# A change to a kernel

A Trainium2 kernel in raw Bass. Each change is traced through the code before it is run; then its result is given, and at the end why.

## The inputs

From the reference program:

~~~python
D_MODEL = 1024
BATCH = 1
SEQ = 512
DEPTH = 2
DEC_BATCH = 8
DEC_SEQ = 4
PAST_LEN = 4096
PAGE_SIZE = 128
MIX_WIDTH = D_MODEL
H_GLA = 4
DV_GLA = (MIX_WIDTH // 2) // H_GLA
DK_GLA = DV_GLA // 2
GATE_RANK = 16
GATE_TEMP = 16.0
H_RET = 4
DK_RET = (MIX_WIDTH // 2) // H_RET
DV_RET = DK_RET
D_FF = ((8 * D_MODEL // 3 + 127) // 128) * 128
CHUNK = 64
ROPE_BASE = 10000.0
EPS = 1e-6
PROJ_SIZES = (H_GLA * DK_GLA, H_GLA * DK_GLA, H_GLA * DV_GLA, H_GLA * DV_GLA, GATE_RANK,
              H_RET * DK_RET, H_RET * DK_RET, H_RET * DV_RET, H_RET * DV_RET)
PROJ_COLS = sum(PROJ_SIZES)
kernel_name = "hymba_gla_retnet_macaron_step"
_drawn_inputs = setup_inputs
def setup_inputs(seed: int = 0) -> dict:
    key = jax.random.key(seed)
    ks = jax.random.split(key, 16)
    f = jnp.float32
    nrm = lambda k, shape, s: jax.random.normal(k, shape, f) * s
    return {
        "x_prompt": nrm(ks[0], (BATCH, SEQ, D_MODEL), 1.0),
        "x_sample": nrm(ks[1], (DEC_BATCH, DEC_SEQ, D_MODEL), 1.0),
        "state_gla": nrm(ks[2], (DEPTH, DEC_BATCH, H_GLA, DK_GLA, DV_GLA), 2.0),
        "state_ret": nrm(ks[3], (DEPTH, DEC_BATCH, H_RET, DK_RET, DV_RET), 2.0),
        "norm_g": 1.0 + nrm(ks[4], (DEPTH, 6, D_MODEL), 0.05),
        "w1_gu": nrm(ks[5], (DEPTH, D_MODEL, 2 * D_FF), D_MODEL ** -0.5),
        "w1_down": nrm(ks[6], (DEPTH, D_FF, D_MODEL), D_FF ** -0.5),
        "w2_gu": nrm(ks[7], (DEPTH, D_MODEL, 2 * D_FF), D_MODEL ** -0.5),
        "w2_down": nrm(ks[8], (DEPTH, D_FF, D_MODEL), D_FF ** -0.5),
        "w_in": nrm(ks[9], (DEPTH, D_MODEL, PROJ_COLS), D_MODEL ** -0.5),
        "w_a2": nrm(ks[10], (DEPTH, GATE_RANK, H_GLA * DK_GLA), GATE_RANK ** -0.5),
        "b_a": nrm(ks[11], (DEPTH, H_GLA * DK_GLA), 0.1),
        "gn_gla": 1.0 + nrm(ks[12], (DEPTH, H_GLA * DV_GLA), 0.05),
        "gn_ret": 1.0 + nrm(ks[13], (DEPTH, H_RET * DV_RET), 0.05),
        "w_out": nrm(ks[14], (DEPTH, MIX_WIDTH, D_MODEL), MIX_WIDTH ** -0.5),
    }
def setup_inputs(seed=0):
    import zlib
    import numpy as np
    out = dict(_drawn_inputs(seed))
    spreads = {}
    factors = {}
    for name, (base, spread) in spreads.items():
        noise = np.random.default_rng([zlib.crc32(name.encode()), seed]).standard_normal(out[name].shape)
        drawn = base * np.exp(spread * noise) if base else spread * noise
        out[name] = __import__('jax').numpy.asarray(drawn.astype(out[name].dtype))
    for name, factor in factors.items():
        out[name] = (out[name] * factor).astype(out[name].dtype)
    return out
~~~

## The kernel

This version passes the check below. Parts that the changes do not touch are left out, as marked.

~~~python
from contextlib import ExitStack
import concourse.bass as bass
from concourse import mybir
F32 = mybir.dt.float32
F32R = mybir.dt.float32r
U8 = mybir.dt.uint8
ALU = mybir.AluOpType
ACT = mybir.ActivationFunctionType
# ... lines 9 to 14 stand in the diff
UNIT_KT = 8
CH = 128
LEVELS = (64, 32, 16, 8, 4, 2, 1)
X_PARTS = 4
class Signal:
    def __init__(self, sem, per_layer):
        self.sem, self.per = sem, per_layer
# ... lines 22 to 31 left out
def trunk_kernel(nc, x_prompt, x_sample, state_gla, state_ret, norm_g, w1_gu, w1_down, w2_gu, w2_down,
                 w_in, w_a2, b_a, gn_gla, gn_ret, w_out, consts, masks,
                 y_prompt, y_sample, gla_p, ret_p, gla_s, ret_s, gammas):
    DEPTH, NS, HG, DKG, DV = state_gla.shape
    HR, DKR = state_ret.shape[2:4]
    TP, D = x_prompt.shape[1:]
    DS = x_sample.shape[1]
    TS = NS * DS
    T = TP + TS
    HALF = T // 2
    KD = D // P
    FF = w1_down.shape[1]
    KF = FF // P
    GR = w_a2.shape[1]
    NCH = TP // CH
    HA = HG + HR
# ... lines 48 to 54 stand in the diff
    V_RET = V_GLA + DEPTH * HG
    V_BA = V_RET + DEPTH * HR
    NV = V_BA + DEPTH * QT
    GLA_V = 2 * HG * DKG
    GLA_G = GLA_V + HG * DV
    A_LO = GLA_G + HG * DV
    RET_Q = A_LO + GR
    RET_K = RET_Q + HR * DKR
    RET_V = RET_K + HR * DKR
    RET_G = RET_V + HR * DV
    IN_GROUPS = (("qk_a", 0), ("q_r", RET_Q), ("k_r", RET_K), ("v_a", GLA_V), ("v_r", RET_V),
# ... lines 66 to 75 stand in the diff
    STEPS = ["q", "k"] + list(range(NL))
    STEP_SLOTS = [6, 8, 10, 12, 14, 15, 16, 17, 18, 19]
# ... lines 78 to 82 left out
    DIAG_SLOT = STEP_SLOTS[-1] + 1
    ROT0 = 1 + UNITS
# ... lines 85 to 91 stand in the diff
                  ("rest of out", S), ("back", S))
    HALF_STEPS = {"out": ("squares", "root"), "scores": ("scores", "state")}
    TAIL_HALF_STEPS = (("back", 0), ("squares", 1), ("turn", 2), ("root", 1), ("scores", 2), ("back", 1), ("state", 2),
# ... lines 95 to 100 stand in the diff
    BACK_BANKS = ((2, 3), (5, 7), (1, 3), (5, 7), (1, 3))
    UPDATE_ORDER = tuple(range(HG, HA)) + tuple(range(HG))
    with ExitStack() as ctx:
        def sb(name, shape, dt=F32):
            return ctx.enter_context(nc.sbuf_tensor(name, shape, dt))
        def sem(name):
            return ctx.enter_context(nc.semaphore(name))
        def sig(name, per_layer):
            return Signal(sem(name), per_layer)
# ... lines 110 to 119 left out
        cst = sb("cst", [P, consts.shape[1]])
# ... lines 121 to 123 left out
        sq = sb("sq", [P, 2, T])
        tmp = sb("tmp", [P, 2, T])
        vecs = sb("vecs", [P, NV])
# ... lines 127 to 132 stand in the diff
            ("ret_state", [P, HR, NS, DV], F32), ("gla_state", [P, QT, NS, DV], F32),
            ("v_tok_s", [TS, HA, P], F32), ("k_tok_s", [TS, HR * P + QT * P], F32))
        sb("xs_place", [P, 2 * KD * T])
        h_hi, h_lo = overlay(("h_hi", [P, KF, T], F32R), ("h_lo", [P, KF, T], F32R))
        x_tok, vec_rows, mask_rows = overlay(("x_tok", [P, NCH + 1, D], F32), ("vec_rows", [P, P], F32),
                                             ("mask_rows", [P, masks.shape[1]], F32))
        y_tok, = overlay(("y_tok", [P, NCH + 1, D], F32))
        (qk_a, b_cum, e_buf, k_lvl, _, q_dec, k_dec, v_t, g_t, q_r, k_r, a_gla, a_gla_s, a_ret_s,
         w_a2_sb) = overlay(
# ... lines 142 to 146 left out
            ("g_t", [P, HA, T], F32),
# ... lines 148 to 154 stand in the diff
            ("a_ret", [P, HR, CH], F32),
            ("s_gla", [P, 2, QT, DV], F32), ("s_ret", [P, 2, HR, DV], F32),
# ... lines 157 to 168 left out
        ps = ctx.enter_context(nc.psum_tensor("ps", [P, 8, 512], F32))
        def pair(i):
            return ps[:, 2 * i:2 * i + 2, 0:HALF]
        def halves(ap):
            return ap.rearrange("p (a t) -> p a t", a=2)
# ... lines 174 to 176 left out
        ident, ones, eps = c("ident"), c("ones"), c("eps")
        cos, sin = c("cos"), c("sin")
        def gain(l, n, k):
            return vecs[:, bass.ds(l * (NN * KD) + (n * KD + k), 1)]
# ... lines 181 to 187 stand in the diff
        hi_split = sem("hi_split")
# ... lines 189 to 195 stand in the diff
        y_sq, y_read = sig("y_sq", 3 * KD), sig("y_read", 3 * KD)
        acc_step = sig("acc_step", 3 * (KD - 2))
        post_sum, post_log, post_ready = sig("post_sum", 3), sig("post_log", 3), sig("post_ready", 3)
        x_ready = sig("x_ready", 3 * KD)
# ... lines 200 to 203 left out
        in_read = sig("in_read", NIN)
# ... lines 205 to 211 left out
        NSTEP = NCH + 1
        turned, v_tok_ready, k_tok_ready = sig("turned", NSTEP), sig("v_tok_ready", NSTEP), sig("k_tok_ready", NSTEP)
        qd_ready, q_zeroed, q_masked = sig("qd_ready", NCH - 1), sig("q_zeroed", 1), sig("q_masked", 1)
# ... lines 215 to 221 stand in the diff
        oh_ready, ol_ready = sig("oh_ready", HA), sig("ol_ready", HA)
# ... lines 223 to 227 left out
        def wait(eng, signal, l, i):
            eng.wait_ge(signal.sem, signal.at(l, i))
# ... lines 230 to 233 left out
        UNIT_ORDER = tuple((u, half) for u in range(UNITS) for half in range(2))
        PAIR_ORDER = ((0, 0), (1, 0), (0, 1), (1, 1)) + UNIT_ORDER[4:]
# ... lines 236 to 243 stand in the diff
            eng.wait_ge(loaded, LOADS)
        YD = KD // 2
        W = YD * P
# ... lines 247 to 263 stand in the diff
                    .then_inc(x_loaded[i], 16)
            def unit(g, u, rows, kt):
                sp.wait_ge(split_ready[split_slot(u, 1)], 2 * g + (u // 2 + 1))
                sp.sem_inc(units_issued, 1)
                sp.dma_start(raw[:, u, 0:kt, :], rows.rearrange("(k p) m -> p k m", p=P)).then_inc(raw_ready[u], 16)
            def k_parts(g, w, l, cols, kts):
                k0 = 0
                for u in range(UNITS):
                    unit(g, u, w[l, k0 * P:(k0 + kts[u]) * P, cols], kts[u])
                    k0 += kts[u]
            def ffn(l, f, w_gu, w_down):
                with sp.Fori(0, UP_GROUPS) as i:
                    for u in range(UNITS):
                        unit(l * GROUPS + UP[f] + i, u, w_gu[l, :, bass.ds(i * (2 * P) + (u // 2 * P + u % 2 * FF), P)], KD)
                with sp.Fori(0, DOWN_GROUPS) as m:
# ... lines 279 to 288 stand in the diff
                ffn(l, 1, w2_gu, w2_down)
            y_rows, y_parts = y_prompt[0].rearrange("(c p) d -> p c d", p=P), NCH // 2
            for sem_, n, dst, src in ((y_copied, NCH, y_rows[:, :, 0:W], y_tok[:, 0:NCH, 0:W]),
# ... lines 292 to 294 left out
                sp.wait_ge(sem_, n)
                sp.dma_start(dst, src).then_inc(stored, 16)
            sp.wait_ge(y_copied, NCH + y_parts + 1)
# ... lines 298 to 301 left out
        def _(pool):
# ... lines 303 to 305 left out
            def group(g, kts, order=UNIT_ORDER):
                for i, (u, half) in enumerate(order):
                    _, k0, n = half_units(kts[u])[half]
                    s = split_slot(u, half)
                    pool.wait_ge(hi_split, g * (2 * UNITS) + (i + 1))
                    pool.tensor_tensor(w_lo[:, s, 0:n, :], raw[:, u, k0:k0 + n, :], w_hi[:, s, 0:n, :].bitcast(F32),
                                       ALU.subtract).then_inc(split_ready[s], 1)
# ... lines 313 to 329 left out
            with pool.Fori(0, DEPTH) as l:
                for f in range(2):
                    group(l * GROUPS + UP[f], FULL_KT, PAIR_ORDER)
                    with pool.Fori(1, UP_GROUPS) as i:
                        group(l * GROUPS + UP[f] + i, FULL_KT)
# ... lines 335 to 343 stand in the diff
        @block.tensor
        def _(pe):
            for s in range(SPLIT_SLOTS):
                pe.sem_inc(split_used[s], 1)
            def wait_split(g, u, half):
                pe.wait_ge(split_ready[split_slot(u, half)], 2 * g + (u // 2 + 3))
            def products(s, k, hi, lo, kx, bank, start, stop):
                for n, (w, v) in enumerate(((w_hi, hi), (w_hi, lo), (w_lo, hi))):
                    for a in range(2):
                        mm = pe.matmul(ps[:, bank + a, 0:HALF], w[:, s, k, :], v[:, kx, a * HALF:(a + 1) * HALF],
                                       start=(start and n == 0), stop=(stop and n == 2))
                return mm
            def unit(g, u, kt, hi, lo, k0, bank, first, last, before_k=None):
                for half, h0, n in half_units(kt):
                    s = split_slot(u, half)
                    wait_split(g, u, half)
                    for k in range(n):
                        if before_k:
                            before_k(k0 + h0 + k)
                        mm = products(s, k, hi, lo, k0 + h0 + k, bank, first and h0 + k == 0, last and h0 + k == kt - 1)
                    mm.then_inc(split_used[s], 1)
            def keep_clock_up(n):
                for _ in range(n):
                    pe.matmul(ps[:, 6, 0:2 * P], ones, cst[:, 0:2 * P], start=True, stop=True)
            def pre_stats(l, q):
                wait(pe, xsq_step, l, q * (KD - 1) + KD - 2)
# ... lines 370 to 393 stand in the diff
                unit(g0, 3, KD, xs_hi, xs_lo, 0, 6, True, True)
                with pe.Fori(1, UP_GROUPS) as i:
                    for par in range(2):
                        pe.wait_ge(up_scaled.sem, l * up_scaled.per + i * 2 + (f * KF + par - 1))
                        up_chunk(g0 + i, par)
                wait(pe, up_scaled, l, f * KF + KF - 2)
                def down_tile(m, par, before_k=None):
                    k0 = 0
                    for u in range(UNITS):
                        unit(l * GROUPS + DOWN[f] + m, u, DOWN_KT[u], h_hi, h_lo, k0, 2 * par, u == 0, u == UNITS - 1,
                             before_k=before_k)
                        k0 += DOWN_KT[u]
                down_tile(0, 0, before_k=lambda k: wait(pe, h_ready, l, f * KF + k))
                down_tile(1, 1)
                with pe.Fori(1, DOWN_GROUPS // 2) as i:
                    for par in range(2):
                        pe.wait_ge(y_read.sem, l * y_read.per + i * 2 + (2 * f * KD + par - 1))
                        down_tile(i * 2 + par, par)
                post_stats(l, 2 * f)
            def post_stats(l, q):
# ... lines 414 to 417 left out
                for a in range(2):
                    mm = pe.matmul(ps[:, 4 + a, 0:HALF], ones, sq[:, (KD - 1) % 2, a * HALF:(a + 1) * HALF], start=False,
                                   stop=True)
                mm.then_inc(post_sum.sem, 1)
# ... lines 422 to 438 stand in the diff
                wait(pe, prod_ready, l, 2 + n)
# ... lines 440 to 443 left out
                for c_ in range(NCH):
                    for hh in range(QT):
                        at = (c_ % 2 * QT + hh) * CH
                        mm = pe.matmul(ps[:, 4 + 2 * (n % 2) + c_ // 2, at:at + CH].rearrange("p (a t) -> p a t", a=2),
# ... lines 448 to 595 left out
            def out_projection(l):
                for m in range(KD):
                    if m >= 2:
                        wait(pe, y_read, l, KD + m - 2)
                    unit(l * GROUPS + (WOUT + m // UNITS), m % UNITS, KD, o_hi, o_lo, 0, 2 * (m % 2), True, True,
                         before_k=(lambda k: wait(pe, ol_ready, l, k)) if m == 0 else None)
# ... lines 602 to 605 left out
            pe.wait_ge(loaded, LOADS)
            pe.transpose(ps[:, 5, 0:NV], vec_rows[0:NV, :], ident[0:NV, 0:NV]).then_inc(vec_turned, 1)
            for d in range(KD):
                mm = pe.transpose(ps[:, 4, d * TS:(d + 1) * TS], x_tok[0:TS, NCH, d * P:(d + 1) * P], ident[0:TS, 0:TS])
            mm.then_inc(x_turned, 1)
# ... lines 611 to 632 stand in the diff
                        n = SCORE_SLOT[t]
# ... lines 634 to 645 left out
            for d in range(KD):
                pe.wait_ge(x_ready.sem, DEPTH * x_ready.per + (X0 - KD + d + 1))
                for c_ in range(NCH):
                    mm = pe.transpose(ps[:, 2 * c_ + d // YD, d % YD * P:(d % YD + 1) * P],
                                      x[:, d, c_ * P:(c_ + 1) * P], ident)
                if d % YD == YD - 1:
                    mm.then_inc(y_turned, 1)
            pe.wait_ge(y_copied, 2)
            for d in range(KD):
                mm = pe.transpose(ps[0:TS, 2 * (d // YD), d % YD * P:(d % YD + 1) * P], x[:, d, TP:T], ident)
# ... lines 656 to 664 stand in the diff
                wait(act, log_sig, l, q)
                act.activation(dst, dst, ACT.Exp, scale=-0.5).then_inc(ready_sig.sem, 1)
            def split_high(g, u, kts, halves_of=(0, 1)):
                for half in halves_of:
                    if half == 0:
                        act.wait_ge(raw_ready[u], g * 16 + 16)
                    _, k0, n = half_units(kts[u])[half]
                    s = split_slot(u, half)
                    act.wait_ge(split_used[s], 2 * g + (u // 2 + 1))
# ... lines 674 to 699 stand in the diff
                for par in range(2):
                    at = l * gate_scaled.per + i * 2 + (f * KF + par + 1)
                    act.wait_ge(gate_scaled.sem, at)
                    act.activation(tmp[:, 0, :], tmp[:, 0, :], ACT.Silu).then_inc(gate_silu.sem, 1)
                    act.wait_ge(h_prod.sem, at)
                    act.activation(h_hi[:, bass.ds(i * 2 + par, 1), :], tmp[:, 0:1, :], ACT.Copy).then_inc(hh_ready.sem, 1)
# ... lines 706 to 737 stand in the diff
                    if m >= 2:
                        wait(act, acc_step, l, q * (KD - 2) + max(m - 2, 1) - 1)
                    act.activation(halves(sq[:, m % 2, :]), pair(m % 2), ACT.Square).then_inc(y_sq.sem, 1)
                    act.activation(halves(y_tile(q, m)), pair(m % 2), ACT.Copy).then_inc(y_read.sem, 1)
# ... lines 742 to 758 left out
            def act_step(l, kind, c_):
# ... lines 760 to 772 left out
                elif kind == "squares":
                    wait(act, o_ready, l, c_)
                    for a in range(2):
# ... lines 776 to 784 stand in the diff
                        .then_inc(states_stored, 16)
                    act.dma_start(ret_p[l, 0].rearrange("h k v -> k h v"), s_ret[:, c_ % 2, :, :])\
                        .then_inc(states_stored, 16)
            def store_sample_state(l, i):
# ... lines 789 to 793 left out
                elif h % 2:
# ... lines 795 to 813 stand in the diff
                    o = act.activation(halves(e_buf[:, q, :]), pair(2 + q), ACT.Abs,
                                       bias=vecs[:, bass.ds(l * QT + (V_BA + q), 1)])
                o.then_inc(z_abs.sem, 1)
                wait(act, z_abs, l, 0)
                act.activation(e_buf[:, :, :], e_buf[:, :, :], ACT.Exp, scale=-1.0).then_inc(z_exp.sem, 1)
                wait(act, z_exp, l, 0)
                act.activation(e_buf[:, :, :], e_buf[:, :, :], ACT.Ln, bias=ones[:, 0:1]).then_inc(z_ln.sem, 1)
                for t in range(SCAN_SLOT, NIN):
# ... lines 822 to 824 left out
                    if t in DIFF_SLOT:
# ... lines 826 to 830 left out
                        else:
                            n = 0 if s == "k" else 1 + s
# ... lines 833 to 838 stand in the diff
                    if t in IN_SLOT_STEPS:
# ... lines 840 to 845 stand in the diff
                        .then_inc(states_loaded, 16)
# ... lines 847 to 852 left out
                for h in range(HA):
                    act.activation(o_hi[:, h, :], v_t[:, h, :], ACT.Copy).then_inc(oh_ready.sem, 1)
# ... lines 855 to 869 left out
        def _(dve):
            def pre_low(l, q, k):
                wait(dve, xh_ready, l, q * KD + k)
                dve.scalar_tensor_tensor(out=xs_lo[:, k, :], in0=x[:, k, :], scalar=gain(l, 2 * q, k),
                                         in1=xs_hi[:, k, :].bitcast(F32), op0=ALU.mult, op1=ALU.subtract)\
                   .then_inc(xs_ready.sem, 1)
            def add_x_squares(l, q):
                for k in range(1, KD):
                    wait(dve, xsq_ready, l, q * KD + k)
                    if k > 1:
                        wait(dve, xsq_step, l, q * (KD - 1) + k - 2)
                    dve.tensor_tensor(x_sq[:, 0, :], x_sq[:, 0, :], x_sq[:, k, :], ALU.add).then_inc(xsq_step.sem, 1)
# ... lines 882 to 907 left out
            def residual(l, q, pre=None):
                wait(dve, post_ready, l, q)
                def scale_y(k):
                    dve.tensor_tensor(y_tile(q, k), y_tile(q, k), acc[:, :], ALU.mult).then_inc(y_scaled.sem, 1)
                scale_y(0)
                for k in range(KD):
# ... lines 914 to 932 stand in the diff
                i += {"v_r": HG, "g_r": HG}.get(kind, 0)
                scale = DKG ** -0.5 if kind == "qk_a" and i < QT else 1.0
                dve.scalar_tensor_tensor(out=halves(out[:, i, :]), in0=src, scalar=scale, in1=r, op0=ALU.mult,
                                         op1=ALU.mult).then_inc(in_read.sem, 1)
            def rotate(l, n):
                buf, scale = (q_r, 1.0) if n < HR else (k_r, DKR ** -0.5)
# ... lines 939 to 1072 left out
            def sum_squares(l, c_):
                n = TS if c_ == S else CH
                wait(dve, o_sq, l, c_)
                if c_:
                    wait(dve, o_normed, l, c_ - 1)
                dve.tensor_reduce(rms[0:n, 0, :], sq[0:n, :, 0:4 * DV].rearrange("p a (h v) -> p a h v", v=DV), AX.X,
                                  ALU.add).then_inc(o_ms.sem, 1)
# ... lines 1080 to 1087 stand in the diff
                    o = dve.tensor_tensor(o_tok[0:n, 4 * a:4 * a + 4, :],
                                          ps[0:n, BANK0[c_] + 2 * a, :].rearrange("p (h v) -> p h v", v=DV),
                                          rms[0:n, 0, 4 * a:4 * a + 4].rearrange("p (h v) -> p h v", v=1)
                                          .broadcast_to([n, 4, DV]), ALU.mult)
                o.then_inc(o_normed.sem, 1)
# ... lines 1093 to 1141 left out
            dve.wait_ge(loaded, LOADS)
            dve.wait_ge(x_turned, 1)
# ... lines 1144 to 1161 stand in the diff
                        take_scores(l, TAKE_SLOT[t])
# ... lines 1163 to 1207 left out
                for m in range(KD):
                    add_squares(l, 1, m)
# ... lines 1210 to 1220 stand in the diff
            dve.wait_ge(y_turned, 3)
            dve.tensor_copy(y_tok[0:TS, NCH, W:2 * W], ps[0:TS, 2, :]).then_inc(y_copied_dve, 1)
# ... lines 1223 to 1226 left out
def _tables(np, HR, DKR, TP, NS, DS):
    TS = NS * DS
    T = TP + TS
# ... lines 1230 to 1236 left out
    half = DKR // 2
# ... lines 1238 to 1264 left out
    return tab, np.concatenate(parts, 1).astype(np.float32), [float(g) for g in gam]
def kernel(**inputs):
# ... lines 1267 to 1273 left out
    DEPTH, NS, HG, DKG, DV = given["state_gla"].shape
    HR, DKR = given["state_ret"].shape[2:4]
    B, TP, D = given["x_prompt"].shape
    DS = given["x_sample"].shape[1]
# ... lines 1278 to 1283 left out
    for i, shape in enumerate(outs):
# ... lines 1285 to 1288 left out
~~~

## The check

Each version is built for the chip and then run in the instruction-level simulator with its race detector on. The run must end, and the outputs must be finite and agree with the reference within bounds. A version can fail by a data race, a semaphore race, a deadlock, NaN or inf, wrong values, a read of memory that it has not written, or a refusal by the build. The simulator fills memory that was never written with NaN and refuses most reads of bytes that still belong to an earlier tile. The race detector takes semaphore waits and drains, with what follows from them, as order. Queue order serves between TensorE's matmuls and transposes, except in the row-tile case below; on another engine it does not order a compute instruction's write after an earlier compute instruction's read, whatever the distance. It also counts as data races, when nothing orders them, two engines on one PSUM bank and 32-partition quadrant, reads included; two matmuls from different row tiles of one tiling mode into one bank and quadrant; and two Pool instructions in which different Q7 cores both read or both write the same 16 partitions, the cores being counted from each operand's start partition. A wait on an engine's compute instruction covers its earlier compute instructions. Most reads of SBUF or PSUM bytes last written under another tensor's name are refused, padding included.

## Change 1, to the kernel above

~~~diff
--- before.py
+++ after.py
@@ -9,6 +9,7 @@
 AX = mybir.AxisListType
 P = 128
 EPS = 1e-6
+LN_EXP = "natural_log_exp_and_others"
 GATE_TEMP = 16.0
 SPLIT_SLOTS = 4
 UNITS = 4
@@ -48,7 +49,6 @@
     QT = HG * DKG // P
     NN = norm_g.shape[1]
     DOWN_KT = [(KF + UNITS - 1 - u) // UNITS for u in range(UNITS)]
-    ALO_KT = [KD // UNITS] * UNITS
     FULL_KT = [KD] * UNITS
     cc, _ = const_layout(HR, T, TS, NS)
     V_GLA = DEPTH * NN * KD
@@ -66,10 +66,10 @@
                  ("g_a", GLA_G), ("g_r", RET_G))
     NIN = 1 + UNITS * len(IN_GROUPS)
     UP_GROUPS, DOWN_GROUPS, OUT_GROUPS = KF // 2, KD, KD // UNITS
-    UP = (0, UP_GROUPS + DOWN_GROUPS + 1 + len(IN_GROUPS) + OUT_GROUPS)
+    UP = (0, UP_GROUPS + DOWN_GROUPS + len(IN_GROUPS) + OUT_GROUPS)
     DOWN = (UP[0] + UP_GROUPS, UP[1] + UP_GROUPS)
     WIN = DOWN[0] + DOWN_GROUPS
-    WOUT = WIN + 1 + len(IN_GROUPS)
+    WOUT = WIN + len(IN_GROUPS)
     GROUPS = DOWN[1] + DOWN_GROUPS
     NL = len(LEVELS)
     SCAN_SLOT = 5
@@ -85,7 +85,8 @@
     V_LAST = 5 * UNITS
     G0 = V_LAST + 1
     S = NCH
-    IN_BANK = [0, 2, 4] + [2 * ((t + 1) % 2) for t in range(3, NIN)]
+    IN_ORDER = (1, 2, 3, 0) + tuple(range(4, NIN))
+    IN_BANK = [6, 0, 2, 4] + [2 * (t % 2) for t in range(4, NIN)]
     IN_SLOT_STEPS = {23: ("turn", 0), 24: ("scores", 0), 25: ("out", 0), 27: ("turn", 1), 28: ("scores", 1)}
     TAIL_STEPS = (("back", 0), ("out", 1), ("turn", 2), ("scores", 2), ("back", 1), ("turn", 3), ("out", 2),
                   ("scores", 3), ("back", 2), ("turn", S), ("out", 3), ("scores", S), ("out", S), ("back", 3),
@@ -95,6 +96,7 @@
                        ("turn", 3), ("squares", 2), ("root", 2), ("scores", 3), ("back", 2), ("state", 3), ("turn", S),
                        ("scores", S), ("squares", 3), ("root", 3), ("back", 3), ("squares", S), ("root", S),
                        ("back", S))
+    TURN_BANKS = (7, 4, 5)
     WARM_UP, WARM_POST, WARM_NORM, WARM_STEP = 7, (7, 0, 6), 2, 1
     assert NCH == 4
     BANK0 = (4, 4, 0, 4, 0)
@@ -127,6 +129,8 @@
         half_gain = sb("half_gain", [P, DEPTH * NN * KD])
         chunk_decay = sb("chunk_decay", [P, QT, NCH + NS])
         rms = sb("rms", [P, 2, HA])
+        a_raw = sb("a_raw", [P, KD, GR])
+        a_w = sb("a_w", [P, KD, 2 * GR], F32R)
         xs_hi, xs_lo = overlay(("xs_hi", [P, KD, T], F32R), ("xs_lo", [P, KD, T], F32R))
         y, = overlay(("y", [P, KD, T], F32))
         ret_state, gla_state, v_tok_s, k_tok_s = overlay(
@@ -148,7 +152,7 @@
             ("q_r", [P, HR, T], F32), ("k_r", [P, HR, T], F32),
             ("a_gla", [P, 2, NCH, 2, CH], F32),
             ("a_gla_s", [TS, 2, 2, TS], F32), ("a_ret_s", [TS, HR, TS], F32),
-            ("w_a2_sb", [GR, QT * P], F32))
+            ("w_a2_sb", [2 * GR, QT * P], F32))
         v_tok, k_tok, a_ret, s_gla, s_ret, o_tok = overlay(
             ("v_tok", [P, 2, HA, P], F32),
             ("k_tok", [P, HR * P + QT * P], F32),
@@ -181,7 +185,7 @@
         def post_gain(l, q, k):
             table = vecs if q == 1 else half_gain
             return table[:, bass.ds(l * (NN * KD) + ((2 * q + 1) * KD + k), 1)]
-        tables_loaded, x_loaded = sem("tables_loaded"), [sem(f"x_loaded{i}") for i in range(X_PARTS)]
+        tables_loaded, masks_loaded, x_loaded = sem("tables_loaded"), sem("masks_loaded"), [sem(f"x_loaded{i}") for i in range(X_PARTS)]
         loaded, vec_turned, vec_ready = sem("loaded"), sem("vec_turned"), sem("vec_ready")
         raw_ready = [sem(f"raw_ready{i}") for i in range(UNITS)]
         units_issued, mask_begun, sample_begun = sem("units_issued"), sem("mask_begun"), sem("sample_begun")
@@ -189,7 +193,8 @@
         split_ready = [sem(f"split_ready{i}") for i in range(SPLIT_SLOTS)]
         split_used = [sem(f"split_used{i}") for i in range(SPLIT_SLOTS)]
         x_turned = sem("x_turned")
-        w_a2_loaded = sem("w_a2_loaded")
+        w_a2_loaded, a_loaded = sem("w_a2_loaded"), sem("a_loaded")
+        a_high, a_split, a_done = sig("a_high", 1), sig("a_split", 1), sig("a_done", 1)
         xh_ready, xs_ready = sig("xh_ready", 3 * KD), sig("xs_ready", 3 * KD)
         xsq_ready, xsq_step, pre_sum = sig("xsq_ready", 3 * KD), sig("xsq_step", 3 * (KD - 1)), sig("pre_sum", 3)
         pre_log, pre_ready = sig("pre_log", 3), sig("pre_ready", 3)
@@ -215,7 +220,7 @@
         ret_scores, a_ret_ready = sig("ret_scores", NSTEP), sig("a_ret_ready", NSTEP)
         state_delta, state_ready = sig("state_delta", NCH), sig("state_ready", NCH)
         o_ready, o_sq, o_ms = sig("o_ready", NSTEP), sig("o_sq", NSTEP), sig("o_ms", NSTEP)
-        o_root, o_rms, o_normed = sig("o_root", NSTEP), sig("o_rms", NSTEP), sig("o_normed", NSTEP)
+        o_log, o_root, o_normed = sig("o_log", NSTEP), sig("o_root", NSTEP), sig("o_normed", NSTEP)
         o_turned, o_gated = sig("o_turned", NSTEP), sig("o_gated", NSTEP)
         v_masked, s_delta, s_updated = sig("v_masked", HA), sig("s_delta", HA), sig("s_updated", HA)
         states_stored, states_loaded = sem("states_stored"), sem("states_loaded")
@@ -236,8 +241,7 @@
         def wait_unit(eng, g, u):
             eng.wait_ge(split_used[split_slot(u, 1)], 2 * g + (u // 2 + 2))
         def wait_in_tile(eng, l, t):
-            j, u = ((t - 1) // UNITS + 1, (t - 1) % UNITS) if t else (0, UNITS - 1)
-            wait_unit(eng, l * GROUPS + (WIN + j), u)
+            wait_unit(eng, l * GROUPS + (WIN + (t - 1) // UNITS), (t - 1) % UNITS)
         def y_tile(q, k):
             return (y_out if q == 1 else y)[:, k, :]
         def ahead_of_wait(eng):
@@ -247,17 +251,10 @@
         X0 = KD + 1
         STATE_DMAS = (2 + QT + HR) * 16
         STATE_LOADS = (QT + HR) * 16
-        LOADS = 7 * 16
+        LOADS = 6 * 16
         @block.sync
         def _(sp):
             sp.dma_start(cst[:, 0:cc["cos"][0]], consts[:, 0:cc["cos"][0]]).then_inc(loaded, 16)
-            sp.dma_start(mask_rows[:, :], masks).then_inc(loaded, 16)
-            sp.dma_start(x_tok[0:TS, NCH, :], x_sample.rearrange("b t d -> (b t) d")).then_inc(loaded, 16)
-            for row, v in ((0, norm_g.rearrange("l n (k p) -> (l n k) p", p=P)),
-                           (V_GLA, gn_gla.rearrange("l (k p) -> (l k) p", p=P)),
-                           (V_RET, gn_ret.rearrange("l (k p) -> (l k) p", p=P)),
-                           (V_BA, b_a.rearrange("l (k p) -> (l k) p", p=P))):
-                sp.dma_start(vec_rows[row:row + v.shape[0], :], v).then_inc(loaded, 16)
             for i in range(X_PARTS):
                 cols = slice(i * D // X_PARTS, (i + 1) * D // X_PARTS)
                 sp.dma_start(x_tok[:, 0:NCH, cols], x_prompt[0, :, cols].rearrange("(c p) d -> p c d", p=P))\
@@ -279,10 +276,9 @@
                     k_parts(l * GROUPS + DOWN[f] + m, w_down, l, bass.ds(m * P, P), DOWN_KT)
             with sp.Fori(0, DEPTH) as l:
                 ffn(l, 0, w1_gu, w1_down)
-                k_parts(l * GROUPS + WIN, w_in, l, slice(A_LO, A_LO + P), ALO_KT)
                 for j, (_, col) in enumerate(IN_GROUPS):
                     for u in range(UNITS):
-                        unit(l * GROUPS + (WIN + 1 + j), u, w_in[l, :, col + u * P:col + (u + 1) * P], KD)
+                        unit(l * GROUPS + (WIN + j), u, w_in[l, :, col + u * P:col + (u + 1) * P], KD)
                 with sp.Fori(0, OUT_GROUPS) as j:
                     for u in range(UNITS):
                         unit(l * GROUPS + WOUT + j, u, w_out[l, :, bass.ds(j * (UNITS * P) + u * P, P)], KD)
@@ -335,9 +331,12 @@
                     with pool.Fori(0, DOWN_GROUPS) as i:
                         group(l * GROUPS + DOWN[f] + i, DOWN_KT)
                     if f == 0:
-                        group(l * GROUPS + WIN, ALO_KT)
-                        with pool.Fori(0, len(IN_GROUPS)) as i:
-                            group(l * GROUPS + (WIN + 1) + i, FULL_KT)
+                        wait(pool, a_high, l, 0)
+                        pool.tensor_tensor(a_w[:, :, GR:2 * GR], a_raw[:, :, :], a_w[:, :, 0:GR].bitcast(F32),
+                                           ALU.subtract).then_inc(a_split.sem, 1)
+                        group(l * GROUPS + WIN, FULL_KT, PAIR_ORDER)
+                        with pool.Fori(1, len(IN_GROUPS)) as i:
+                            group(l * GROUPS + WIN + i, FULL_KT)
                         mask_queries(l)
                         with pool.Fori(0, OUT_GROUPS) as i:
                             group(l * GROUPS + WOUT + i, FULL_KT)
@@ -370,24 +369,24 @@
                 for a in range(2):
                     mm = pe.matmul(ps[:, 6 + a, 0:HALF], ones, x_sq[:, 0, a * HALF:(a + 1) * HALF], start=True, stop=True)
                 mm.then_inc(pre_sum.sem, 1)
-            def x_split(l, q):
-                return lambda k: wait(pe, xs_ready, l, q * KD + k)
             def up_chunk(g, par):
                 for j in range(2):
                     unit(g, 2 * par + j, KD, xs_hi, xs_lo, 0, 4 * par + 2 * j, True, True)
-            def ffn(l, f):
-                g0 = l * GROUPS + UP[f]
-                keep_clock_up(WARM_UP)
+            def first_pair(l, q, g0):
                 for half, k0, n in half_units(KD):
                     for j in range(2):
                         wait_split(g0, j, half)
                     for k in range(n):
-                        wait(pe, xs_ready, l, 2 * f * KD + k0 + k)
+                        wait(pe, xs_ready, l, q * KD + k0 + k)
                         for j in range(2):
                             mm = products(split_slot(j, half), k, xs_hi, xs_lo, k0 + k, 2 * j, k0 + k == 0,
                                           k0 + k == KD - 1)
                             if k == n - 1:
                                 mm.then_inc(split_used[split_slot(j, half)], 1)
+            def ffn(l, f):
+                g0 = l * GROUPS + UP[f]
+                keep_clock_up(WARM_UP)
+                first_pair(l, 2 * f, g0)
                 unit(g0, 2, KD, xs_hi, xs_lo, 0, 4, True, True)
                 pre_stats(l, 2 * f)
                 wait(pe, pre_log, l, 2 * f)
@@ -422,17 +421,26 @@
                 keep_clock_up(WARM_POST[q])
             def in_tile(l, t):
                 j, u = (t - 1) // UNITS, (t - 1) % UNITS
-                if t >= 3:
-                    wait(pe, in_read, l, t - 2 if t >= 5 else t - 3)
-                unit(l * GROUPS + (WIN + 1 + j), u, KD, xs_hi, xs_lo, 0, IN_BANK[t], True, True)
+                if t >= 4:
+                    wait(pe, in_read, l, t - 2 if t >= 6 else t - 4)
+                unit(l * GROUPS + (WIN + j), u, KD, xs_hi, xs_lo, 0, IN_BANK[t], True, True)
+            def gate_tile(l):
+                wait(pe, a_split, l, 0)
+                wait(pe, pre_log, l, 1)
+                for k in range(KD):
+                    for n, v in enumerate((xs_hi, xs_lo)):
+                        for a in range(2):
+                            mm = pe.matmul(ps[0:2 * GR, IN_BANK[0] + a, 0:HALF], a_w[:, k, :],
+                                           v[:, k, a * HALF:(a + 1) * HALF], start=(k == 0 and n == 0),
+                                           stop=(k == KD - 1 and n == 1))
+                mm.then_inc(a_done.sem, 1)
             def gate_logits(l):
-                wait(pe, in_read, l, 2)
-                pe.wait_ge(w_a2_loaded, l * 16 + 16)
-                wait(pe, pre_log, l, 1)
+                wait(pe, in_read, l, 3)
+                pe.wait_ge(w_a2_loaded, l * 32 + 32)
                 for q in range(QT):
                     for a in range(2):
                         mm = pe.matmul(ps[:, 4 + 2 * q + a, 0:HALF], w_a2_sb[:, q * P:(q + 1) * P],
-                                       tmp[0:GR, 0, a * HALF:(a + 1) * HALF], start=True, stop=True)
+                                       tmp[0:2 * GR, 0, a * HALF:(a + 1) * HALF], start=True, stop=True)
                 mm.then_inc(z_ready.sem, 1)
             def level_scores(l, n):
                 m = LEVELS[n]
@@ -611,22 +619,21 @@
             for d in range(KD):
                 if d % (KD // X_PARTS) == 0:
                     pe.wait_ge(x_loaded[d // (KD // X_PARTS)], 16)
-                if d >= 4:
-                    pe.wait_ge(x_ready.sem, d - 2)
+                if d == 2:
+                    pe.wait_ge(vec_ready, 1)
+                else:
+                    pe.wait_ge(x_ready.sem, max(d - 1, 1))
                 for c_ in range(NCH):
-                    mm = pe.transpose(ps[:, d % 4, c_ * P:(c_ + 1) * P], x_tok[:, c_, d * P:(d + 1) * P], ident)
+                    mm = pe.transpose(ps[:, TURN_BANKS[d % 3], c_ * P:(c_ + 1) * P], x_tok[:, c_, d * P:(d + 1) * P], ident)
                 mm.then_inc(x_turned, 1)
             with pe.Fori(0, DEPTH) as l:
                 ffn(l, 0)
-                k0 = 0
-                for u in range(UNITS):
-                    unit(l * GROUPS + WIN, u, ALO_KT[u], xs_hi, xs_lo, k0, 0, u == 0, u == UNITS - 1,
-                         before_k=x_split(l, 1))
-                    k0 += ALO_KT[u]
-                for t in range(1, NIN):
+                first_pair(l, 1, l * GROUPS + WIN)
+                in_tile(l, 3)
+                pre_stats(l, 1)
+                gate_tile(l)
+                for t in range(UNITS, NIN):
                     in_tile(l, t)
-                    if t == 1:
-                        pre_stats(l, 1)
                     if t == UNITS:
                         gate_logits(l)
                     if t in SCORE_SLOT:
@@ -656,9 +663,10 @@
             mm.then_inc(y_turned, 1)
         @block.scalar
         def _(act):
-            def pre_tile(l, q, k, done):
-                act.wait_ge(x_ready.sem, done)
+            def pre_high(l, q, k):
+                act.wait_ge(x_ready.sem, l * x_ready.per + (X0 + (q - 1) * KD + k + 1))
                 act.activation(xs_hi[:, k, :], x[:, k, :], ACT.Copy, scale=gain(l, 2 * q, k)).then_inc(xh_ready.sem, 1)
+            def pre_square(l, q, k):
                 act.activation(x_sq[:, k, :], x[:, k, :], ACT.Square).then_inc(xsq_ready.sem, 1)
             def inverse_root(l, q, dst, bank_pair, log_sig, ready_sig):
                 act.activation(halves(dst), pair(bank_pair), ACT.Ln, bias=eps, scale=1.0 / D).then_inc(log_sig.sem, 1)
@@ -674,26 +682,31 @@
                     act.activation(w_hi[:, s, 0:n, :], raw[:, u, k0:k0 + n, :], ACT.Copy).then_inc(hi_split, 1)
             def split_in(l, t):
                 if t < NIN:
-                    split_high(l * GROUPS + (WIN + 1 + (t - 1) // UNITS), (t - 1) % UNITS, FULL_KT)
+                    split_high(l * GROUPS + (WIN + (t - 1) // UNITS), (t - 1) % UNITS, FULL_KT)
                 else:
                     split_high(l * GROUPS + WOUT, t - NIN, FULL_KT)
+            def first_group(l, q):
+                return l * GROUPS + (UP[0], WIN, UP[1])[q]
             def pre_norm(l, q):
-                first_up = l * GROUPS + UP[q // 2]
+                g = first_group(l, q)
+                if l == 0 and q == 0:
+                    for k in range(KD):
+                        pre_high(l, q, k)
+                        if 1 <= k <= 4:
+                            split_high(g, (k - 1) % 2, FULL_KT, ((k - 1) // 2,))
+                    act.dma_start(cst[:, cc["cos"][0]:], consts[:, cc["cos"][0]:]).then_inc(tables_loaded, 16)
+                    act.dma_start(mask_rows[:, :], masks).then_inc(masks_loaded, 16)
+                    for k in range(KD):
+                        pre_square(l, q, k)
+                else:
+                    for k in range(KD):
+                        pre_high(l, q, k)
+                        pre_square(l, q, k)
+                for u in (2, 3):
+                    split_high(g, u, FULL_KT)
                 if q == 0:
-                    split_high(first_up, 0, FULL_KT, (0,))
-                    split_high(first_up, 1, FULL_KT, (0,))
-                for k in range(KD):
-                    pre_tile(l, q, k, l * x_ready.per + (X0 + (q - 1) * KD + k + 1))
-                    if q == 0 and k == 1:
-                        split_high(first_up, 0, FULL_KT, (1,))
-                        split_high(first_up, 1, FULL_KT, (1,))
-                    if q == 1 and k in (3, 5):
-                        split_high(l * GROUPS + WIN, (k + 1) // 2, ALO_KT)
-                for n in range(2):
-                    if q == 1:
-                        split_in(l, 1 + n)
-                    else:
-                        split_high(first_up, 2 + n, FULL_KT)
+                    act.dma_start(a_raw[:, :, :], w_in[l, :, A_LO:A_LO + GR].rearrange("(k p) m -> p k m", p=P))\
+                        .then_inc(a_loaded, 16)
                 wait(act, pre_sum, l, q)
                 inverse_root(l, q, rstd_pre[:, :], 3, pre_log, pre_ready)
             def up_pair(l, f, i, next_kts):
@@ -706,32 +719,37 @@
                     for u in (2 * par, 2 * par + 1):
                         split_high(l * GROUPS + UP[f] + i + 1, u, next_kts)
             def up(l, f):
+                act.preload_act_table(ACT.Silu)
                 with act.Fori(0, UP_GROUPS - 1) as i:
                     up_pair(l, f, i, FULL_KT)
                 up_pair(l, f, UP_GROUPS - 1, DOWN_KT)
+            def first_units(l, q, units):
+                if q == 2 and l == DEPTH - 1:
+                    return
+                g = first_group(l + q // 2, (q + 1) % 3)
+                for u, half in units:
+                    split_high(g, u, FULL_KT, (half,))
             def split_before(l, q, g0, m):
-                if q != 1 and m + 1 < KD:
+                if m + 1 == KD:
+                    first_units(l, q, PAIR_ORDER[0:3])
+                elif q != 1:
                     split_high(g0 + m + 1, 0, DOWN_KT)
                     split_high(g0 + m + 1, 1, DOWN_KT, (0,))
-                elif q == 0:
-                    split_high(l * GROUPS + WIN, 0, ALO_KT)
-                    split_high(l * GROUPS + WIN, 1, ALO_KT, (0,))
-                elif q == 1 and m + 1 == KD:
-                    split_high(l * GROUPS + UP[1], 0, FULL_KT, (0,))
-                    split_high(l * GROUPS + UP[1], 1, FULL_KT, (0,))
-                    split_high(l * GROUPS + UP[1], 0, FULL_KT, (1,))
             def split_behind(l, q, g0, m):
-                if q != 1 and m + 1 < KD:
+                if m + 1 == KD:
+                    first_units(l, q, PAIR_ORDER[3:4])
+                elif q != 1:
                     split_high(g0 + m + 1, 1, DOWN_KT, (1,))
                     split_high(g0 + m + 1, 2, DOWN_KT)
                     split_high(g0 + m + 1, 3, DOWN_KT)
-                elif q == 0:
-                    split_high(l * GROUPS + WIN, 1, ALO_KT, (1,))
-                elif q == 1 and m + 2 < KD:
+                elif m + 2 < KD:
                     split_high(g0 + (m + 2) // UNITS, (m + 2) % UNITS, FULL_KT)
-                elif q == 1 and m + 1 == KD:
-                    split_high(l * GROUPS + UP[1], 1, FULL_KT, (1,))
             def post_norm(l, q, g0, last_unit, after_tile=None):
+                if q != 1:
+                    act.preload_act_table_set(LN_EXP)
+                if q == 0:
+                    act.wait_ge(a_loaded, l * 16 + 16)
+                    act.activation(a_w[:, :, 0:GR], a_raw[:, :, :], ACT.Copy).then_inc(a_high.sem, 1)
                 for m in range(KD):
                     split_before(l, q, g0, m)
                     wait_unit(act, *last_unit(g0, m))
@@ -776,9 +794,15 @@
                         o = act.activation(sq[0:n, a, 0:4 * DV], ps[0:n, b0 + 2 * a, :], ACT.Square)
                     o.then_inc(o_sq.sem, 1)
                 elif kind == "root":
+                    if c_ == 0:
+                        act.preload_act_table_set(LN_EXP)
                     wait(act, o_ms, l, c_)
-                    act.activation(rms[0:n, 1, :], rms[0:n, 0, :], ACT.Sqrt, bias=eps[0:n], scale=1.0 / DV)\
-                        .then_inc(o_root.sem, 1)
+                    act.activation(rms[0:n, 1, :], rms[0:n, 0, :], ACT.Ln, bias=eps[0:n], scale=1.0 / DV)\
+                        .then_inc(o_log.sem, 1)
+                    wait(act, o_log, l, c_)
+                    act.activation(rms[0:n, 0, :], rms[0:n, 1, :], ACT.Exp, scale=-0.5).then_inc(o_root.sem, 1)
+                    if c_ == 0:
+                        act.preload_act_table(ACT.Silu)
                 if kind == "root" and c_ == NCH - 1:
                     wait(act, state_ready, l, c_)
                     act.dma_start(gla_p[l, 0].rearrange("(q p) k v -> (p k) q v", p=2), s_gla[:, c_ % 2, :, :])\
@@ -795,19 +819,25 @@
                     wait(act, s_updated, l, i)
                     act.dma_start(gla_s[l, :, h - 1:h + 1].rearrange("b p k v -> (p k) b v"),
                                   gla_state[:, h // 2, :, :]).then_inc(states_stored, 16)
+            act.preload_act_table_set(LN_EXP)
+            act.dma_start(x_tok[0:TS, NCH, :], x_sample.rearrange("b t d -> (b t) d")).then_inc(loaded, 16)
+            for row, v in ((0, norm_g.rearrange("l n (k p) -> (l n k) p", p=P)),
+                           (V_GLA, gn_gla.rearrange("l (k p) -> (l k) p", p=P)),
+                           (V_RET, gn_ret.rearrange("l (k p) -> (l k) p", p=P)),
+                           (V_BA, b_a.rearrange("l (k p) -> (l k) p", p=P))):
+                act.dma_start(vec_rows[row:row + v.shape[0], :], v).then_inc(loaded, 16)
             act.wait_ge(vec_turned, 1)
             act.activation(vecs[:, :], ps[:, 5, 0:NV], ACT.Copy).then_inc(vec_ready, 1)
             act.wait_ge(vec_ready, 1)
             act.activation(half_gain[:, :], vecs[:, 0:DEPTH * NN * KD], ACT.Copy, scale=0.5).then_inc(vec_ready, 1)
-            act.wait_ge(raw_ready[1], 16)
-            act.dma_start(cst[:, cc["cos"][0]:], consts[:, cc["cos"][0]:]).then_inc(tables_loaded, 16)
-            with act.Fori(0, DEPTH) as l:
+            for l in range(DEPTH):
                 pre_norm(l, 0)
                 up(l, 0)
                 post_norm(l, 0, l * GROUPS + DOWN[0], down_unit)
-                act.dma_start(w_a2_sb[:, :], w_a2[l]).then_inc(w_a2_loaded, 16)
+                for i in range(2):
+                    act.dma_start(w_a2_sb[i * GR:(i + 1) * GR, :], w_a2[l]).then_inc(w_a2_loaded, 16)
                 pre_norm(l, 1)
-                for t in range(3, SCAN_SLOT + 2):
+                for t in range(UNITS + 1, SCAN_SLOT + 2):
                     split_in(l, t)
                 wait(act, z_ready, l, 0)
                 for q in range(QT):
@@ -833,6 +863,8 @@
                             wait(act, diff_ready, l, n)
                             act.activation(e_buf[:, :, :], e_buf[:, :, :], ACT.Exp, scale=1.0 / GATE_TEMP)\
                                 .then_inc(exp_ready.sem, 1)
+                    if t == G0 - 1:
+                        act.preload_act_table(ACT.Silu)
                     if t >= G0:
                         wait(act, in_read, l, t)
                         act.activation(g_t[:, t - G0, :], g_t[:, t - G0, :], ACT.Silu).then_inc(silu_done.sem, 1)
@@ -840,6 +872,7 @@
                         kind, c_ = IN_SLOT_STEPS[t]
                         for part in HALF_STEPS.get(kind, (kind,)):
                             act_step(l, part, c_)
+                act.preload_act_table_set(LN_EXP)
                 wait(act, in_read, l, NIN - 1)
                 for h in range(HR):
                     act.dma_start(ret_state[:, h, :, :], state_ret[l, :, h].rearrange("b k v -> k b v"))\
@@ -914,19 +947,22 @@
                     if k + 1 < KD:
                         scale_y(k + 1)
                     if pre is not None and k >= 2:
-                        pre_low(l, pre, k - 2)
+                        pre_low(*pre, k - 2)
                     wait(dve, y_scaled, l, q * KD + k)
                     dve.scalar_tensor_tensor(out=x[:, k, :], in0=y_tile(q, k), scalar=post_gain(l, q, k), in1=x[:, k, :],
                                              op0=ALU.mult, op1=ALU.add).then_inc(x_ready.sem, 1)
                 if pre is not None:
-                    pre_low(l, pre, KD - 2)
-                    pre_low(l, pre, KD - 1)
-                    add_x_squares(l, pre)
+                    pre_low(*pre, KD - 2)
+                    pre_low(*pre, KD - 1)
+                    add_x_squares(*pre)
             def take_tile(l, t):
-                wait_in_tile(dve, l, t)
+                if t:
+                    wait_in_tile(dve, l, t)
+                else:
+                    wait(dve, a_done, l, 0)
                 src, r = pair(IN_BANK[t] // 2), halves(rstd_pre[:, :])
                 if t == 0:
-                    dve.tensor_tensor(halves(tmp[0:GR, 0, :]), src[0:GR], r[0:GR], ALU.mult).then_inc(in_read.sem, 1)
+                    dve.tensor_tensor(halves(tmp[0:2 * GR, 0, :]), src[0:2 * GR], r[0:2 * GR], ALU.mult).then_inc(in_read.sem, 1)
                     return
                 kind, i = IN_GROUPS[(t - 1) // UNITS][0], (t - 1) % UNITS
                 out = {"qk_a": qk_a, "v_a": v_t, "q_r": q_r, "k_r": k_r, "v_r": v_t, "g_a": g_t, "g_r": g_t}[kind]
@@ -1080,8 +1116,6 @@
             def norm_outputs(l, c_):
                 n = TS if c_ == S else CH
                 wait(dve, o_root, l, c_)
-                dve.reciprocal(rms[0:n, 0, :], rms[0:n, 1, :]).then_inc(o_rms.sem, 1)
-                wait(dve, o_rms, l, c_)
                 if c_:
                     wait(dve, o_turned, l, c_ - 1)
                 for a in range(2):
@@ -1144,18 +1178,21 @@
             dve.tensor_copy(x[:, :, TP:T], ps[:, 4, 0:KD * TS].rearrange("p (d t) -> p d t", t=TS)).then_inc(x_ready.sem, 1)
             for d in range(KD):
                 dve.wait_ge(x_turned, d + 2)
-                dve.tensor_copy(x[:, d, 0:TP], ps[:, d % 4, :]).then_inc(x_ready.sem, 1)
+                dve.tensor_copy(x[:, d, 0:TP], ps[:, TURN_BANKS[d % 3], :]).then_inc(x_ready.sem, 1)
+                if d >= 2:
+                    pre_low(0, 0, d - 2)
+            pre_low(0, 0, KD - 2)
+            pre_low(0, 0, KD - 1)
+            add_x_squares(0, 0)
+            dve.wait_ge(masks_loaded, 16)
             dve.tensor_copy(msk[:, :], mask_rows[:, :])
-            with dve.Fori(0, DEPTH) as l:
-                for k in range(KD):
-                    pre_low(l, 0, k)
-                add_x_squares(l, 0)
+            for l in range(DEPTH):
                 up(l, 0)
                 for m in range(KD):
                     add_squares(l, 0, m)
-                residual(l, 0, pre=1)
-                for t in range(NIN):
-                    if t == 0:
+                residual(l, 0, pre=(l, 1))
+                for t in IN_ORDER:
+                    if t == IN_ORDER[0]:
                         wait(dve, pre_ready, l, 1)
                         dve.wait_ge(tables_loaded, 16)
                     if t in TAKE_SLOT:
@@ -1210,11 +1247,11 @@
                     update_sample_state(l, m)
                     if m + 2 < HA:
                         mask_values(l, m + 2)
-                residual(l, 1, pre=2)
+                residual(l, 1, pre=(l, 2))
                 up(l, 1)
                 for m in range(KD):
                     add_squares(l, 2, m)
-                residual(l, 2)
+                residual(l, 2, pre=(l + 1, 0) if l + 1 < DEPTH else None)
             dve.wait_ge(y_turned, 2)
             for c_ in range(NCH // 2, NCH):
                 dve.tensor_copy(y_tok[:, c_, W:2 * W], ps[:, 2 * c_ + 1, :]).then_inc(y_copied_dve, 1)
~~~

### Trace

**Step 1. The diff in order.**
- `LN_EXP` added; `ALO_KT` dropped; `UP[1]`, `WOUT`, `GROUPS` each lose one group.
- `IN_ORDER` = 1,2,3,0,4..; `IN_BANK` = 6,0,2,4,0,2,..; `TURN_BANKS` = 7,4,5.
- New SBUF `a_raw` (512 B a partition) and `a_w` (1024 B); `w_a2_sb` grows to 32 rows.
- New semaphores `masks_loaded`, `a_loaded`, `a_high`, `a_split`, `a_done`; `o_rms` becomes `o_log`.
- `LOADS` 7 to 6 times 16; small loads move from SP to ACT.
- Pool: computes the low half of `a_w`; first WIN group in `PAIR_ORDER`.
- PE: `first_pair` shared, `gate_tile` new, `gate_logits` contracts 32 rows, x transposes through three banks.
- ACT: `pre_high`/`pre_square` apart, `first_units`, table preloads, root by Ln and Exp, Python loop over `l`.
- DVE: first `pre_low` calls between the x copies, mask copy later, `pre=(l+1,0)`, reciprocal removed.

**Step 2. Start loads.** Increments of `loaded`: one `cst` DMA on SP, then `x_sample` and four `vec_rows` DMAs on ACT, 6*16 = 96 = `LOADS`. Waiters ask for the full sum, so no partial completion can satisfy them. Masks have their own semaphore, and DVE waits 16 before the copy. Destinations are disjoint.

**Step 3. Could x transposes hit a bank still being read?** Bank 4 holds the sample part, bank 5 the turned vectors. d=0: bank 7, `x_ready`>=1. d=1: bank 4, `max(0,1)`=1, the sample copy. d=2: bank 5, `vec_ready`>=1, the ACT read. d=3: bank 7, wait 2 = copy of d=0. d=5: bank 5, wait 4 = copy of d=2. d=7: bank 4, wait 6 = copy of d=4. DVE waits `x_turned` d+2 and reads the same bank. Warm-up matmuls use bank 6, unused here; `first_pair` uses banks 0 to 3. `unit(g0, 2...)` writes 4 and 5 after `xs_ready` for k=7, whose `pre_low` follows every copy. No conflict.

**Step 4. Does the interleaved start deadlock?** ACT waits `x_ready` >= 9-8+k+1 = k+2 for `pre_high(k)`; that is the copy of d=k. DVE calls `pre_low(d-2)` after copy d. ACT splits at k=1..4 give (0,0),(1,0),(0,1),(1,1), which is `PAIR_ORDER`; these need only loaded weights and PE's initial increments. `add_x_squares` runs after all `pre_low`, and ACT's squares wait for nothing from it. Units 2 and 3 need `first_pair`, whose inputs are by then all issued. It moves on.

**Step 5. Mask copy and reused bytes.** `mask_rows` shares an overlay with `x_tok`; the h buffers appear to use that place. Later ACT writes of h wait on `gate_scaled` and `h_prod`, DVE increments after the copy. `h_lo` writes depend on ACT's `hh_ready`, whose chain also contains a later DVE increment. That closes the write-after-read without relying on DVE queue order. The overlay helper is left out.

**Step 6. Do the splits match Pool's order?** At q=0, m=7, `first_units` uses `first_group(l,1)` = WIN for (0,0),(1,0),(0,1), then (1,1). `pre_norm(l,1)` gives units 2 and 3, then `split_in` 5 and 6 give WIN+1 units 0 and 1. Tiles 1..4 are WIN units 0..3. Pool uses `PAIR_ORDER` for WIN, then plain order. At q=1 the target is UP[1]; at q=2 it is UP[0] of l+1, and the last layer returns. `hi_split` therefore counts 8 per group. At m=7 the new splits wait for slots that units 2 and 3 of the last down group use; those units were split behind m=6, so PE can free them.

**Step 7. Projection banks.** Tiles 1,2,3 use banks 0-1, 2-3, 4-5; stats then gate use 6-7. `gate_tile` waits `pre_log`, ACT's read of 6-7. DVE reads 1,2,3,0,4,5. Tile 4 (bank 0) waits `in_read` index 0 = tile 1. Tile 5 (bank 2) waits index 1 = tile 2. Tile 6 waits index 4 = tile 4; tile 7 index 5 = tile 5. `gate_logits` writes 4 to 7 after index 3, meaning tiles 3 and 0 are both read. Tile 3 writes bank 4 after `xs_ready`, which follows `post_ready` and thus ACT's read of the post sum. Other waits with index 1 to 3 now cover at least the same projection tiles as before.

**Step 8. Is there a cycle through the gate?** ACT: `a_high` at the start of `post_norm`, needing only the DMA. Pool: waits it after the DOWN[0] groups, then subtracts. ACT does not wait for that subtraction before supplying down splits. PE: stats after tile 3; ACT reaches `pre_sum` after splitting unit 3, whose slots `first_pair` freed. `split_in` 6 needs tile 4, which needs DVE's tile 1, which needs `pre_ready`, already issued. DVE's tile 0 needs `a_done`. `z_ready` follows. No cycle.

**Step 9. Gate bytes and values.** `a_w` columns 0..15 come from ACT, 16..31 from Pool after `a_high`; PE waits `a_split`, covering both. Output rows 0..31 hold hi and lo weights against xs_hi plus xs_lo. Both banks start at k=0, n=0 and stop at k=7, n=1. `w_a2` sits in rows 0..15 and 16..31, so contraction over 32 sums both halves. Two DMAs a layer give 32; the wait is `l * 32 + 32`. Are next-layer writes to `a_raw` and `a_w` ordered? Pool read to `a_split` to gate to `z_ready`, which ACT waits before layer 1's DMA and copy: ordered. Operands: Pool touches SBUF only; DVE takes one PSUM input. 32 output columns fit one quadrant.

**Step 10. rms.** DVE reduces to rms[0]; ACT Ln to rms[1]; wait `o_log`; Exp to rms[0]; DVE waits `o_root` and reads rms[0]. exp(-0.5 ln(v)) is the inverse root. The next reduce waits `o_normed` c-1; the next Ln waits `o_ms`, which follows the preceding `o_root`. The Trainium skill's page "ScalarE: Activation LUTs" puts exp and ln together in this set and measures exp errors of at most about 165 ULP, small here.

**Step 11. Layer crossing.** `residual(0,2,pre=(1,0))`: ACT waits 24+k+2; the residual reaches 9+16+k+1 = 26+k, equal. If `y[k]` aliases `xs_hi[k]`, it is read by that very residual step before `x_ready`. `xsq_step` and `xs_ready` rise q0,q1,q2 per layer as indexed. Last layer passes None, and the closing waits keep their counts. An integer `l` fits every printed `bass.ds` and index.

**Step 12. Remaining places.** The preload method bodies and the full SBUF total are not printed; growth is 1.5 KiB. Removed names `x_split`, `ALO_KT`, `pre_tile`, `o_rms` have no printed use left.

**Step 13. Weighing.** No fault was reached. The riskiest new access is `gate_tile` into banks 6-7, closed before it by `wait(pe, pre_log, l, 1)` and after it by DVE's wait on `a_done` and `wait(pe, in_read, l, 3)`. The forecast is a pass, with leftover doubt in unseen slot maps and space.

Verdict before the run: it passes the check (chance of passing: 82 in 100).

### Result

The version passed the check. It also gave the right result on a Trainium2 chip.

## Why change 1 passed

A near version failed with a data race:

~~~text
PsumBankConflict: PSUM bank conflict (core 0): PE WRITE(ps) and the earlier DVE READ(ps) both use PSUM bank 0, partitions 0-31, and nothing orders them: the earlier instruction is DVE instruction #8 and engine PE is only synchronized with DVE instructions through #6.
Prior Instruction I-8175 : DVE TensorCopy wait:S[x_turned]>=6 out=[dt.float32@x_set+2176:[[4352, 128], [1, 512]]] in=[dt.float32@ps_set:[[4096, 128], [1, 512]]]  update:S[x_ready]++1
[cut]
~~~

From that version to this one:

~~~diff
--- before.py
+++ after.py
@@ -97,4 +97,5 @@
                        ("scores", S), ("squares", 3), ("root", 3), ("back", 3), ("squares", S), ("root", S),
                        ("back", S))
+    TURN_BANKS = (7, 4, 5)
     WARM_UP, WARM_POST, WARM_NORM, WARM_STEP = 7, (7, 0, 6), 2, 1
     assert NCH == 4
@@ -619,8 +620,10 @@
                 if d % (KD // X_PARTS) == 0:
                     pe.wait_ge(x_loaded[d // (KD // X_PARTS)], 16)
-                if d >= 4:
-                    pe.wait_ge(x_ready.sem, d - 2)
+                if d == 2:
+                    pe.wait_ge(vec_ready, 1)
+                else:
+                    pe.wait_ge(x_ready.sem, max(d - 1, 1))
                 for c_ in range(NCH):
-                    mm = pe.transpose(ps[:, d % 4, c_ * P:(c_ + 1) * P], x_tok[:, c_, d * P:(d + 1) * P], ident)
+                    mm = pe.transpose(ps[:, TURN_BANKS[d % 3], c_ * P:(c_ + 1) * P], x_tok[:, c_, d * P:(d + 1) * P], ident)
                 mm.then_inc(x_turned, 1)
             with pe.Fori(0, DEPTH) as l:
@@ -1176,5 +1179,5 @@
             for d in range(KD):
                 dve.wait_ge(x_turned, d + 2)
-                dve.tensor_copy(x[:, d, 0:TP], ps[:, d % 4, :]).then_inc(x_ready.sem, 1)
+                dve.tensor_copy(x[:, d, 0:TP], ps[:, TURN_BANKS[d % 3], :]).then_inc(x_ready.sem, 1)
                 if d >= 2:
                     pre_low(0, 0, d - 2)
~~~

The easiest place to break was the start. DVE now calls `pre_low(0, 0, d - 2)` between the x copies, so `xs_ready` can reach 1 once the copy of d=2 is done, while later copies still read PSUM. Besides the weight splits, `first_pair` waits only for `xs_ready` per k, and it writes banks 0 to 3.

The near version turned x through `d % 4`. Its message names DVE #8, waiting `x_turned>=6` and writing at +2176 = 4*544: the copy of d=4, reading bank 0. PE was ordered only through #6, the copy of d=3, which its last wait `d - 2` = 5 covers. The PE write is unnamed; likely it is the first matmul of `first_pair`.

Here `TURN_BANKS = (7, 4, 5)` keeps every x copy off banks 0 to 3. `max(d - 1, 1)` orders reuse after three turns, and `vec_ready` protects bank 5 at d=2. Units 2 and 3 write banks 4 to 7 only after `first_pair` has waited for `xs_ready` of k=7, and that `pre_low` follows all copies.

The kernel before the change also used `d % 4`, but every `pre_low` there came after the last x copy, and that protected it. The rule is in the message: two engines on one PSUM bank and quadrant need an order. The Trainium skill's page "PSUM — Partial Sum Buffer" reports it as a hardware error.

The trace in hindsight. The forecast was right. Step 3 decided it: x turns avoid banks 0 to 3, and the writes to 4 and 5 follow every copy. It left unit 3 in banks 6 and 7 unstated, though the same `xs_ready` wait covers it.

Step 7 is false in "now cover at least the same projection tiles as before": with `IN_ORDER` starting 1, 2, 3, 0, index 1 covers tiles 1 and 2 instead of 0 and 1, and index 2 covers 1 to 3; tile 0 is covered only from index 3.

Step 5 on the h overlay, step 6 and step 8 on slots, and step 11's "If" rested on left-out lines. The pass settles that the preload calls and the space build; the separate chip run gave the right result.

To carry over. When a producer's first outputs are moved in between copies that still read PSUM, recheck which banks its consumer writes after the first signal, because that signal no longer implies that the later copies are done.
